# A change to a kernel

A Trainium2 kernel in raw Bass for eight cores. Each change is traced through the code before it is run; then its result is given, and at the end why.

## The inputs

From the reference program:

~~~python
D_MODEL = 1024
BATCH = 1
SEQ = 512
DEPTH = 1
CHUNK = 64
EPS = 1e-6
NEG_INF = -1e30
SSD_EXPAND = 2
D_SSD = SSD_EXPAND * D_MODEL
SSD_HEAD_DIM = 64
SSD_HEADS = D_SSD // SSD_HEAD_DIM
SSD_GROUPS = 4
SSD_STATE = 128
CONV_K = 4
CONV_DIM = D_SSD + 2 * SSD_GROUPS * SSD_STATE
ATTN_HEAD_DIM = 64
ATTN_HEADS = D_MODEL // ATTN_HEAD_DIM
ATTN_KV_HEADS = 4
ROPE_DIM = ATTN_HEAD_DIM // 4
ROPE_THETA = 500000.0
IDX_HEADS = 8
IDX_DIM = 64
DSA_MAX_TOPK = 256
QBLOCK = 128
IN_SIZES = (D_SSD, CONV_DIM, SSD_HEADS,
            ATTN_HEADS * ATTN_HEAD_DIM, ATTN_KV_HEADS * ATTN_HEAD_DIM, ATTN_KV_HEADS * ATTN_HEAD_DIM,
            IDX_HEADS * IDX_DIM, IDX_DIM, IDX_HEADS,
            D_MODEL, D_MODEL)
IN_DIM = sum(IN_SIZES)
PEER_HEADS = 8
PEER_TOPK = 16
N_KEYS = 128
N_EXPERTS = N_KEYS * N_KEYS
PEER_DKEY = 128
PEER_BLOCK = 128
kernel_name = "hybrid_ssd_dsa_peer_adaln_block"
~~~

The reference program's inputs, by name, type and shape, before any split over the cores:

~~~text
x: float32 [1, 512, 1024]
c: float32 [1, 1024]
positions: int32 [1, 512]
w_ada: float32 [1, 1024, 6144]
b_ada: float32 [1, 6144]
g_norm1: float32 [1, 1024]
g_norm2: float32 [1, 1024]
w_in: float32 [1, 1024, 9320]
conv_w: float32 [1, 4, 3072]
conv_b: float32 [1, 3072]
dt_bias: float32 [1, 32]
a_log: float32 [1, 32]
d_skip: float32 [1, 32]
g_ssd: float32 [1, 2048]
q_norm_g: float32 [1, 64]
k_norm_g: float32 [1, 64]
w_ssd_br: float32 [1, 2048, 1024]
w_attn_br: float32 [1, 1024, 1024]
w_out: float32 [1, 1024, 1024]
w_peer_q: float32 [1, 1024, 1024]
peer_subkeys: float32 [1, 8, 2, 128, 64]
peer_u: float32 [1, 16384, 1024]
peer_v: float32 [1, 16384, 1024]
~~~

## The kernel

This version passes the check below. Parts that the changes do not touch are left out, as marked.

~~~python
from contextlib import ExitStack
from itertools import islice
import numpy as np
import concourse.bass as bass
from concourse import mybir
P = 128
CORES = 8
T, D = 512, 1024
OWN = T // CORES
OWN0 = T - OWN
NT, NK = T // P, D // P
EPS = 1e-6
BIG = 1e30
SSD_H, SSD_P, SSD_G, SSD_N = 32, 64, 4, 128
D_SSD = SSD_H * SSD_P
NY = D_SSD // P
GH = SSD_H // SSD_G
NX = (D_SSD + 2 * SSD_G * SSD_N) // P
CONV_K = 4
AH, KVH, DH = 16, 4, 64
HH = AH // 2
IH = 8
TOPK = 128
ROT = 8
ROPE_THETA = 500000.0
PH, PK, NKEYS = 8, 16, 128
QH = PH // 2
C_Z, C_XS, C_B, C_C, C_DT = 0, 2048, 4096, 4608, 5120
C_Q, C_K, C_QI, C_KI, C_WI, C_G = 5152, 6176, 6688, 7200, 7264, 7272
NSMALL = SSD_H + DH + IH
CW = 512
UW = 1024
RING = 8
AC = 512
THIRD = 2 * D
SLOTS = QH * PK
TWO_PI = 2 * np.pi
# ... lines 38 to 40 left out
MAGIC = 12582912.0
PI_F = 3.1415925
OWN_PRODUCTS = ("z0", "z1", "gs", "ga")
ROW_TILES = (3, 8, 12)
FIRST_ROUNDS = 5
ATTN0 = 6
TP_BANK = (2, 3, 4, 5, 6, 4, 5, 6, 7)
OUT_UNITS = [(n, j) for n in range(2) for j in (0, 2, 1, 3)]
# ... lines 49 to 56 left out
    tiles = iter([("b", j) for j in range(4)] + [(f"xs{b}", j) for b in range(SSD_G) for j in range(4)])
# ... lines 58 to 65 left out
SIDE = [("br_a", 7), ("out", OUT_UNITS[0][1]), ("out", OUT_UNITS[1][1])]
ALL_UNITS = unit_names()
UNITS = [u for u in ALL_UNITS if u not in SIDE]
UNIT_AT = {n: i for i, n in enumerate(UNITS)}
VEC_ORDER = {u: i for i, u in enumerate(u for u in UNITS if u[0] == "ada0")}
ROW_ORDER = {u: i for i, u in enumerate(u for u in UNITS if u[0] == "row")}
SPLIT = {u: i for i, u in enumerate(u for u in UNITS if u[0] == "b" or u[0].startswith("xs"))}
PE_UNITS = [u for u in ALL_UNITS if u not in SPLIT and u not in VEC_ORDER and u not in ROW_ORDER]
LAST = {u[0]: u for u in PE_UNITS}
PE_ORDER = {u: i for i, u in enumerate(u for u in PE_UNITS if LAST[u[0]] != u)}
class Steps:
    def __init__(self, eng, sem):
        self.eng, self.sem, self.n = eng, sem, 0
    def __call__(self, ins):
        ins.then_inc(self.sem, 1)
        self.n += 1
        return ins
    def wait(self, behind=0):
        if self.n > behind:
            self.eng.wait_ge(self.sem, self.n - behind)
def build(nc, A):
    F, R, U32, I32 = mybir.dt.float32, mybir.dt.float32r, mybir.dt.uint32, mybir.dt.int32
    ALU, ACT, AX = mybir.AluOpType, mybir.ActivationFunctionType, mybir.AxisListType
    BASE = 16512
    KB = 1024
    def at(name, shape, kb, dt=F):
        return nc.alloc_sbuf_tensor_at(name, shape, dt, offset=BASE + int(kb * KB))
    cpos = [64 * KB]
    def const(name, shape, dt=F):
        n = 4 * int(np.prod(shape[1:]))
        t = nc.alloc_sbuf_tensor_at(name, shape, dt, offset=BASE + cpos[0])
        cpos[0] += (n + 31) // 32 * 32
        assert cpos[0] <= 85 * KB, name
        return t
    hTh, hTl = at("hTh", [P, NK, T], 0, R), at("hTl", [P, NK, T], 16, R)
    ring = at("ring", [P, RING, UW], 32)
    ident, ones, tri, after = const("ident", [P, P]), const("ones", [P, P]), const("tri", [P, P]), const("after", [P, P])
# ... lines 103 to 114 left out
    wS, eacs = const("wS", [P, NT, SSD_H]), const("eacs", [P, SSD_H // 2])
    wi = const("wi", [P, IH // 2])
    side0 = nc.alloc_sbuf_tensor_at("side0", [P, UW], F, offset=BASE + cpos[0])
    dt, ad, w_small = const("dt", [P, NT, SSD_H]), const("ad", [P, NT, SSD_H]), const("w_small", [P, NK, NSMALL])
    sm = const("sm", [P, 96])
    xT = at("xT", [P, NK, T], 85)
# ... lines 121 to 139 left out
    kiT = at("kiT", [P, T], 175)
    qT = at("qT", [P, HH // 2, P], 173)
    qiT = at("qiT", [P, 2, P], 177)
    mb = at("mb", [P, T], 180)
    y = at("y", [P, D_SSD // 2], 182)
    z = at("z", [P, D_SSD // 2], 186)
    rr = at("rr", [P, SSD_H, OWN], 182)
    gs, ga = at("gs", [P, CW], 190), at("ga", [P, CW], 192)
    attn = at("attn", [P, HH * DH], 194)
    cacC = at("cacC", [P, SSD_G, OWN], 190)
    cC = at("cC", [P, SSD_G, OWN], 206)
    cbm = at("cbm", [P, SSD_G, OWN], 192)
    hsq = at("hsq", [P, NT * KVH + HH, DH], 196)
    rot = at("rot", [P, 4, 32, ROT], 202)
    spl = at("spl", [P, 4, P], 141)
    rl = at("rl", [P, 4, T], 149)
    sco, work = at("sco", [P, T], 196), at("work", [P, T], 198)
    selm, eqm, cum = at("selm", [P, T], 200), at("eqm", [P, T], 202), at("cum", [P, T], 204)
    pm, pexp, pts = at("pm", [P, 2, T], 196), at("pexp", [P, 2, T], 200), at("pts", [P, 2, NT, P], 109)
    ytmp, ysq = at("ytmp", [P, CW], 204), at("ysq", [P, CW], 204)
# ... lines 160 to 182 left out
    NB, OVER_RING = len(row_kb), len(row_kb) - RING
    ctx = ExitStack()
    with ctx:
        bank = [ctx.enter_context(nc.psum_tensor(f"bank{i}", [P, 512], F)) for i in range(8)]
        def sem(name):
            return ctx.enter_context(nc.semaphore(name))
# ... lines 189 to 194 left out
        late_in, row_mm, row_out, row_added = sem("late_in"), sem("row_mm"), sem("row_out"), sem("row_added")
        row_scaled, msh_done, h_scaled, h_hi = sem("row_scaled"), sem("msh_done"), sem("h_scaled"), sem("h_hi")
        h_lo, w_hi, w_lo = sem("h_lo"), sem("w_hi"), sem("w_lo")
        sq_done, sq_pair, ssq_done, mean_done = sem("sq_done"), sem("sq_pair"), sem("ssq_done"), sem("mean_done")
        root_done, h_ready = sem("root_done"), sem("h_ready")
        kv_done, kv_out, small_done, small_out = sem("kv_done"), sem("kv_out"), sem("small_done"), sem("small_out")
        qi_done, qi_out, q_done, q_out = sem("qi_done"), sem("qi_out"), sem("q_done"), sem("q_out")
        rope_arg, rope_done, k_ready, q_ready = sem("rope_arg"), sem("rope_done"), sem("k_ready"), sem("q_ready")
        dt_in, sp_act, sp_ln, ad_done = sem("dt_in"), sem("sp_act"), sem("sp_ln"), sem("ad_done")
        c_done, c_first, c_conv, c_ready = sem("c_done"), sem("c_first"), sem("c_conv"), sem("c_ready")
        tile_done, tile_first, conv_done, silu_done = sem("tile_done"), sem("tile_first"), sem("conv_done"), sem("silu_done")
        rr_done, suf_done, suf_exp, seg_done, seg_exp = sem("rr_done"), sem("suf_done"), sem("suf_exp"), sem("seg_done"), sem("seg_exp")
        cb_done, m_done, w_done = sem("cb_done"), sem("m_done"), sem("w_done")
        tp_done, tp_out = sem("tp_done"), sem("tp_out")
        ix_done, rl_done, ixs_done, fold_done, ixm_done = sem("ix_done"), sem("rl_done"), sem("ixs_done"), sem("fold_done"), sem("ixm_done")
        xt_done, xt_out, st_done, st_out, yo_done, y_out = sem("xt_done"), sem("xt_out"), sem("st_done"), sem("st_out"), sem("yo_done"), sem("y_out")
        own_done, own_out = sem("own_done"), sem("own_out")
        s_done, negmax, exp_done, pt_done = sem("s_done"), sem("negmax"), sem("exp_done"), sem("pt_done")
        pt_out, pv_done, attn_done = sem("pt_out"), sem("pv_done"), sem("attn_done")
# ... lines 214 to 224 left out
        block = ctx.enter_context(nc.Block())
        N_FIRST, N_CONSTS, N_LATE = 3, 16, 7
        product_done = {"kv": (kv_done, NT), "qi": (qi_done, 1), "q": (q_done, 1), "c": (c_done, 1),
                        "br_s": (brs_done, 1), "br_a": (bra_done, 1), "out": (o_done, 1)}
        for b, name in enumerate(OWN_PRODUCTS):
            product_done[name] = (own_done, b + 1)
        def unit(u):
            return side[SIDE.index(u)][:] if u in SIDE else ring[:, UNIT_AT[u] % RING]
        def wait_unit(eng, u):
            if u in SIDE:
                eng.wait_ge(side_in, 16 * len(SIDE))
                return
            i = UNIT_AT[u]
            eng.wait_ge(unit_in[i % RING], 16 * (i // RING + 1))
        def lo_hi(t, h):
            return t[64 * h:64 * h + 64]
        @block.sync
        def _(sp):
# ... lines 243 to 258 left out
            for k in range(0, NK, 4):
                sp.dma_start(xT[:, k:k + 4], x3[:, k:k + 4]).then_inc(x_in[k // 4], 16)
            for i in range(4):
                load(i)
# ... lines 263 to 274 left out
            def half_rows(t, n, r, done):
                for h in range(2):
                    sp.dma_start(lo_hi(t, h), A[n][2 * r + h:2 * r + h + 1, :].partition_broadcast(64)).then_inc(done, 16)
            half_rows(gssd, "g_ssd", 0, consts_in)
            half_rows(gt1, "b_rows", 0, consts_in)
# ... lines 280 to 302 left out
        def _(pool):
# ... lines 304 to 323 left out
            def low_part(u):
                m = SPLIT[u]
                pool.wait_ge(w_hi, m + 1)
                pool.tensor_tensor(wlo[m % 2][:], unit(u), whi[:, m % 2].bitcast(F), ALU.subtract).then_inc(w_lo, 1)
            for k in range(NK):
                pool.wait_ge(h_scaled, k + 1)
                pool.wait_ge(msh_done, k + 1)
                pool.tensor_tensor(xT[:, k], xT[:, k], msh[:, k % 2], ALU.add).then_inc(h_ready, 1)
            for k in range(NK):
                pool.wait_ge(h_hi, k + 1)
                pool.tensor_tensor(hTl[:, k], xT[:, k], hTh[:, k].bitcast(F), ALU.subtract).then_inc(h_lo, 1)
            for u in UNITS:
                if u in SPLIT:
                    low_part(u)
                elif u in ROW_ORDER:
                    row, k = u[1] // NK, u[1] % NK
                    if k == 0:
# ... lines 341 to 343 left out
                        else:
                            pool.wait_ge(mod_mm, NK // 2)
                        pool.tensor_scalar(ada[:], unit(u), cT[:, 0:1], 0.0, ALU.mult, ALU.add).then_inc(row_added, 1)
                    else:
                        pool.wait_ge(row_scaled, ROW_ORDER[u] - row)
                        pool.wait_ge(row_added, ROW_ORDER[u])
                        pool.tensor_tensor(ada[:], ada[:], unit(u), ALU.add).then_inc(row_added, 1)
            for n in range(2 * SLOTS):
                s = n % SLOTS
# ... lines 353 to 366 left out
        def _(act):
# ... lines 368 to 370 left out
            for k in range(NK):
                if k % 4 == 0:
                    act.wait_ge(x_in[k // 4], 16)
                act.activation(xsq[:, k], xT[:, k], ACT.Square).then_inc(sq_done, 1)
            act.wait_ge(consts_made, 1)
            act.wait_ge(ssq_done, 1)
            act.activation(rms[:, 0], bank[7][:], ACT.Sqrt, scale=1.0 / D, bias=eps[:]).then_inc(root_done, 1)
            def high_part(u):
                m = SPLIT[u]
                wait_unit(act, u)
                if m >= 2:
                    act.wait_ge(tile_done, m - 1)
                act.activation(whi[:, m % 2], unit(u), ACT.Copy).then_inc(w_hi, 1)
            tile_unit = list(SPLIT)
            for k in range(NK):
                act.wait_ge(mod_out, k // 2 + 1)
                if k >= 2:
                    act.wait_ge(h_ready, k - 1)
                act.activation(msh[:, k % 2], mask[:], ACT.Copy, scale=mod[:, k, 0:1]).then_inc(msh_done, 1)
            for k in range(NK):
                act.wait_ge(h_ready, k + 1)
                act.activation(hTh[:, k], xT[:, k], ACT.Copy).then_inc(h_hi, 1)
            act.activation(own_h[:], xT[:, :, OWN0:], ACT.Copy).then_inc(h_hi, 1)
            act.wait_ge(rope_arg, 2)
            act.activation(cosT[:], cosT[:], ACT.Sin).then_inc(rope_done, 1)
            act.activation(sinT[:], sinT[:], ACT.Sin).then_inc(rope_done, 1)
            for t in range(NT):
                act.wait_ge(kv_done, t + 1)
                act.activation(kk[:, t, 0:KVH].rearrange("p h d -> p (h d)"), bank[t][:, 0:256], ACT.Copy).then_inc(kv_out, 1)
                act.activation(vt[:, t], bank[t][:, 256:512], ACT.Copy).then_inc(kv_out, 1)
            sm4 = bank[4][:, 0:NT * 96].rearrange("p (t c) -> p t c", t=NT)
            act.wait_ge(small_done, 1)
            act.activation(dt[:], sm4[:, :, 0:SSD_H], ACT.Copy).then_inc(small_out, 1)
            act.activation(kk[:, :, KVH], sm4[:, :, SSD_H:96], ACT.Copy).then_inc(small_out, 1)
            act.wait_ge(mean_done, 1)
            act.activation(sm[:, 32:48], sm[:, 0:16], ACT.Sqrt).then_inc(root_done, 1)
            act.wait_ge(qi_done, 1)
            act.activation(qq[:, HH:].rearrange("p h d -> p (h d)"), bank[5][:, 0:256], ACT.Copy).then_inc(qi_out, 1)
            act.activation(wi[:], bank[5][:, 256:260], ACT.Copy, scale=float(IH ** -0.5)).then_inc(qi_out, 1)
            act.wait_ge(dt_in, 1)
            act.activation(spl[:, 0], spl[:, 1], ACT.Exp, scale=-1.0).then_inc(sp_act, 1)
            act.activation(alog[:], alog[:], ACT.Exp).then_inc(sp_act, 1)
            act.wait_ge(sp_ln, 1)
            act.activation(spl[:, 2], spl[:, 2], ACT.Ln).then_inc(sp_act, 1)
            act.wait_ge(q_done, 1)
            act.activation(qq[:, 0:HH].rearrange("p h d -> p (h d)"), bank[6][:], ACT.Copy).then_inc(q_out, 1)
            act.wait_ge(mean_done, 2)
            act.activation(sm[:, 48:56], sm[:, 16:24], ACT.Sqrt).then_inc(root_done, 1)
            high_part(tile_unit[0])
            high_part(tile_unit[1])
            act.wait_ge(c_done, 1)
            for f in range(SSD_G):
                m = NX - SSD_G + f
                act.activation(cacC[:, f], bank[7][:, f * P + 64:f * P + P], ACT.Identity, scale=convw[:, m, 3:4],
                               bias=convb[:, m:m + 1]).then_inc(c_first, 1)
            def first_tap(n):
                m = NY + n if n < 4 else n - 4
                act.wait_ge(tile_done, n + 1)
                if n >= 2:
                    act.wait_ge(silu_done, n - 1)
                act.activation(cacc[:, n % 2], bank[n % 2][:], ACT.Identity, scale=convw[:, m, 3:4],
                               bias=convb[:, m:m + 1]).then_inc(tile_first, 1)
                if 0 < n < len(tile_unit) - 2:
                    high_part(tile_unit[n + 2])
            def silu(n):
                act.wait_ge(conv_done, n + 1)
                if n >= 6:
                    act.wait_ge(xt_done, n - 5)
                act.activation(bT[:, n] if n < 4 else xsl[:, n % 2], cacc[:, n % 2], ACT.Silu).then_inc(silu_done, 1)
            tp_dst = [kT[:, 0], kT[:, 1], kiT[:], qT[:].rearrange("p j c -> p (j c)"), qiT[:].rearrange("p j c -> p (j c)")]
            tp_dst += [btok[:, k].rearrange("p g n -> p (g n)") for k in range(NT)]
            def tp_evac(n):
                act.wait_ge(tp_done, n + 1)
                w = 256 if n == 4 else 512
                act.activation(tp_dst[n], bank[TP_BANK[n]][:, 0:w], ACT.Copy).then_inc(tp_out, 1)
            for n in range(3):
                tp_evac(n)
            act.wait_ge(c_conv, SSD_G)
            act.activation(cC[:], cacC[:], ACT.Silu).then_inc(c_ready, 1)
            first_tap(0)
# ... lines 451 to 459 left out
                silu(n)
            def scaled_row(j):
                if j % NK:
                    wait_unit(act, ("row", j))
                    act.activation(unit(("row", j)), unit(("row", j)), ACT.Copy, scale=cT[:, j % NK:j % NK + 1]).then_inc(row_scaled, 1)
            scaled_row(1)
            act.wait_ge(suf_done, 1)
            act.activation(wS[:, 0:3].rearrange("p t h -> p (t h)"), bank[2][:, 0:96], ACT.Exp).then_inc(suf_exp, 1)
            act.activation(wS[0:64, 3], bank[2][0:64, 96:128], ACT.Exp).then_inc(suf_exp, 1)
            act.activation(eacs[:], bank[3][:, 0:16], ACT.Exp).then_inc(suf_exp, 1)
            act.wait_ge(ixs_done, 1)
            for g in range(SSD_G):
                act.wait_ge(seg_done, g + 1)
                act.activation(mT[64:128, GH * g:GH * g + GH].rearrange("p h l -> p (h l)"), bank[4 + g][64:128, :],
                               ACT.Exp).then_inc(seg_exp, 1)
            def state_copy(g):
                act.wait_ge(st_done, g + 1)
                if g:
                    act.wait_ge(yo_done, g)
                act.activation(st[:], bank[5][:], ACT.Copy).then_inc(st_out, 1)
            def y_square(g):
                p0 = slice(64 * (g // 2), 64 * (g // 2) + 64)
                act.wait_ge(yz_done, g + 1)
                if g:
                    act.wait_ge(ysq_done, g)
                act.activation(ysq[p0], y[p0, CW * (g % 2):CW * (g % 2) + CW], ACT.Square,
                               accum_out=sm[p0, 64 + g:65 + g]).then_inc(ysq_done, 1)
            def y_sqrt(g):
                p0 = slice(64 * (g // 2), 64 * (g // 2) + 64)
                act.wait_ge(ysq_done, g + 1)
                act.activation(sm[p0, 72 + g:73 + g], sm[p0, 64 + g:65 + g], ACT.Sqrt, scale=1.0 / CW, bias=eps[p0]).then_inc(root_done, 1)
            def y_transposed(g):
                act.wait_ge(yt_done, g + 1)
                act.activation(yT[:, 4 * g:4 * g + 4].rearrange("p j t -> p (j t)"), bank[6][:, 0:256], ACT.Copy).then_inc(yt_out, 1)
            def own_product(i):
                dst = (z[:, 0:CW], z[:, CW:], gs[:], ga[:])[i]
                act.wait_ge(own_done, i + 1)
                act.activation(dst, bank[3][:], ACT.Silu if i < 2 else ACT.Sigmoid).then_inc(own_out, 1)
            for t in range(NY):
# ... lines 499 to 505 left out
                if a == HH + 1:
                    act.wait_ge(quarters_done, 1)
                    act.activation(attnT[:].rearrange("p j c -> p (j c)"), bank[4][:], ACT.Copy).then_inc(quarters_out, 1)
                if t and t % 4 == 0:
                    own_product(t // 4 - 1)
# ... lines 511 to 516 left out
                if 0 <= a < HH:
                    act.wait_ge(pt_done, a + 1)
                    if a >= 2:
                        act.wait_ge(pv_done, a - 1)
                    act.activation(pts[:, a % 2].rearrange("p t c -> p (t c)"), bank[4][:], ACT.Copy).then_inc(pt_out, 1)
                if t >= 5 and t % 4 == 1:
                    state_copy((t - 5) // 4)
# ... lines 524 to 535 left out
            for i in range(2):
                act.wait_ge(quarters_done, 2 + i)
                act.activation(mgT[:, 2 * i:2 * i + 2].rearrange("p j c -> p (j c)"), bank[(5, 3)[i]][:, 256 * i:256 * i + 256],
                               ACT.Copy).then_inc(quarters_out, 1)
            for i in range(2):
                act.wait_ge(x1_done, i + 1)
# ... lines 542 to 545 left out
            for i in range(2):
                act.wait_ge(quarters_done, 4 + i)
                act.activation(h2T[:, 2 * i:2 * i + 2].rearrange("p j c -> p (j c)"), bank[(5, 7)[i]][:, 256 * i:256 * i + 256],
                               ACT.Copy).then_inc(quarters_out, 1)
            for j in range(QH):
                act.wait_ge(pq_done, j + 1)
                act.activation(pq[:, j * P:(j + 1) * P], bank[j][:, 0:P], ACT.Copy).then_inc(pq_out, 1)
                act.wait_ge(pqt_done, j + 1)
                act.activation(pqT[:, j], bank[4 + j % 2][:, 0:P], ACT.Copy).then_inc(pqt_out, 1)
                act.wait_ge(sc_done, j + 1)
                act.activation(sc[:, j, 0], bank[6][:, 0:NKEYS], ACT.Copy).then_inc(sc_out, 1)
                act.activation(sc[:, j, 1], bank[7][:, 0:NKEYS], ACT.Copy).then_inc(sc_out, 1)
            act.wait_ge(h2f_done, 1)
            for h in range(2):
                act.activation(h2[:, CW * h:CW * h + CW], bank[h][:], ACT.Copy).then_inc(h2_out, 1)
            def best_exp(j):
                act.wait_ge(idx_ready, 2 * j + 2)
                act.activation(gex[:, PK * j:PK * j + PK], sv[:, j], ACT.Exp, bias=gsm[:, j, 0:1],
                               accum_out=gsm[:, j, 1:2]).then_inc(gexp_done, 1)
            def gelu(j):
                act.wait_ge(dot_done, PK * j + PK)
                act.activation(gel[:, PK * j:PK * j + PK], dots[:, PK * j:PK * j + PK], ACT.Gelu).then_inc(gelu_done, 1)
# ... lines 568 to 579 left out
        def _(dve):
            step = Steps(dve, dve_step)
            def do(ins):
                step(ins)
                step.wait()
# ... lines 585 to 603 left out
            def h_tiles(n):
                ks = slice(2 * n, 2 * n + 2)
                dve.wait_ge(mod_mm, n + 1)
                do(dve.tensor_tensor(mod[:, ks], bank[5 + n % 2][:, 0:4].rearrange("p (k i) -> p k i", i=2), bada[:, ks], ALU.add))
                dve.sem_inc(mod_out, 1)
                do(dve.scalar_tensor_tensor(a1[:, ks], mod[:, ks, 1], 1.0, g1[:, ks], ALU.add, ALU.mult))
                for k in (2 * n, 2 * n + 1):
                    dve.scalar_tensor_tensor(xT[:, k], xT[:, k], a1[:, k:k + 1], rms[:, 1], ALU.mult, ALU.mult).then_inc(h_scaled, 1)
            dve.wait_ge(cond_done, 1)
            ada_unit(0, 0)
# ... lines 614 to 643 left out
            NKH = NT * KVH
# ... lines 645 to 661 left out
            def rope(blocks):
# ... lines 663 to 673 left out
                step.wait()
            dve.wait_ge(kv_out, 2 * NT)
            head_norm([(kk[:, t, 0:KVH], KVH * t) for t in range(NT)], 0, NKH, kg)
            dve.wait_ge(rope_done, 2)
# ... lines 678 to 687 left out
            do(dve.scalar_tensor_tensor(r_, w_, -1.0, v_, ALU.add, ALU.add))
            dve.sem_inc(sp_ln, 1)
            dve.wait_ge(sp_act, 3)
            do(dve.tensor_tensor(w_, w_, v_, ALU.add))
            do(dve.tensor_tensor(w_, w_, u_, ALU.mult))
            do(dve.reciprocal(r_, r_))
            do(dve.tensor_tensor(w_, w_, r_, ALU.mult))
            do(dve.scalar_tensor_tensor(dt[:], dt[:], 0.0, w_, ALU.max, ALU.add))
            do(dve.tensor_tensor(dt[:], dt[:], maskt[:].unsqueeze(2).to_broadcast([P, NT, SSD_H]), ALU.mult))
            do(dve.scalar_tensor_tensor(ad[:], dt[:], -1.0, alog[:].unsqueeze(1).to_broadcast([P, NT, SSD_H]), ALU.mult, ALU.mult))
            dve.sem_inc(ad_done, 1)
            dve.tensor_tensor(rr[64:128], tri[64:128, 64:128].unsqueeze(1).to_broadcast([64, SSD_H, OWN]),
                              ad[64:128, 3].unsqueeze(2).to_broadcast([64, SSD_H, OWN]), ALU.mult).then_inc(rr_done, 1)
            dve.wait_ge(q_out, 1)
            head_norm([(qq[:, 0:HH], NKH)], NKH, HH, qg)
            dve.wait_ge(qi_out, 2)
            rope([(qq[:], NT, (KVH + 1) * NT)])
            dve.sem_inc(q_ready, 1)
            for f in range(SSD_G):
                m = NX - SSD_G + f
                dve.wait_ge(c_first, SSD_G)
                for k in range(1, CONV_K):
                    ins = dve.scalar_tensor_tensor(cacC[:, f], bank[7][:, f * P + 64 - k:f * P + P - k],
# ... lines 711 to 715 left out
            def conv(n):
                m = NY + n if n < 4 else n - 4
                dve.wait_ge(tile_first, n + 1)
                for k in range(1, CONV_K):
                    ins = dve.scalar_tensor_tensor(cacc[:, n % 2, k:], bank[n % 2][:, 0:T - k], convw[:, m, 3 - k:4 - k],
                                                   cacc[:, n % 2, k:], ALU.mult, ALU.add)
                    if k < CONV_K - 1:
                        do(ins)
                    else:
                        ins.then_inc(conv_done, 1)
            def index_scores():
                for n in range(4):
                    dve.wait_ge(rl_done, n + 1)
                    if n == 0:
                        ins = dve.tensor_scalar(sco[:], rl[:, 0], wi[:, 0:1], None, ALU.mult)
                    else:
                        ins = dve.scalar_tensor_tensor(sco[:], rl[:, n], wi[:, n:n + 1], sco[:], ALU.mult, ALU.add)
                    do(ins)
                dve.sem_inc(ixs_done, 1)
            def index_mask():
                dve.wait_ge(fold_done, 1)
                do(dve.tensor_tensor(sco[:], bank[6][:], mask[:], ALU.mult))
                dve.sem_inc(ixm_done, 1)
                do(dve.tensor_scalar(work[:], mask[:], -1.0, BIG, ALU.add, ALU.mult))
                do(dve.tensor_tensor(sco[:], sco[:], work[:], ALU.add))
            def top_rounds(a, b):
                for r in range(a, b):
                    src = sco if r == 0 else work
                    do(dve.max(sm[:, 0:8], src[:]))
                    if r < TOPK // 8 - 1:
                        do(dve.match_replace(work[:], sm[:, 0:8], src[:], -3e38))
            def select():
                do(dve.tensor_scalar(selm[:], sco[:], sm[:, 7:8], 0.0, ALU.is_gt, ALU.add, accum_out=sm[:, 8:9]))
                do(dve.tensor_scalar(eqm[:], sco[:], sm[:, 7:8], None, ALU.is_equal))
                do(dve.tensor_tensor_scan(cum[:], eqm[:], eqm[:], 0.0, ALU.add, ALU.max))
                do(dve.tensor_scalar(sm[:, 9:10], sm[:, 8:9], -1.0, float(TOPK), ALU.mult, ALU.add))
                do(dve.scalar_tensor_tensor(cum[:], cum[:], sm[:, 9:10], eqm[:], ALU.is_le, ALU.mult))
                do(dve.tensor_tensor(selm[:], selm[:], cum[:], ALU.add))
                do(dve.tensor_scalar(mb[:], selm[:], -1.0, BIG, ALU.add, ALU.mult))
                do(dve.tensor_scalar(eqm[:], mask[:], -1.0, BIG, ALU.add, ALU.mult))
                do(dve.tensor_tensor(mb[:], mb[:], eqm[:], ALU.min))
            def mod_row(row, b, n):
                dve.wait_ge(row_mm, n)
                dve.tensor_tensor(row[:], bank[b][:], row[:], ALU.add).then_inc(row_out, 1)
            conv(0)
            index_scores()
            conv(1)
            conv(2)
            index_mask()
            top_rounds(0, 2)
            conv(3)
            top_rounds(2, FIRST_ROUNDS)
            dve.wait_ge(suf_exp, 3)
            step(dve.tensor_tensor(wS[:, 0:3], wS[:, 0:3], dt[:, 0:3], ALU.mult))
            step(dve.tensor_tensor(wS[0:64, 3], wS[0:64, 3], dt[0:64, 3], ALU.mult))
            step(dve.tensor_copy(wS[64:128, 3], dt[64:128, 3]))
            step.wait()
            dve.sem_inc(w_done, 1)
            def own_pairs():
                dve.wait_ge(cb_done, 1)
                do(dve.tensor_tensor(cbm[64:128], bank[2][64:128, P:P + SSD_G * OWN].rearrange("p (g l) -> p g l", g=SSD_G),
                                     tri[64:128, 64:128].unsqueeze(1).to_broadcast([64, SSD_G, OWN]), ALU.mult))
                for g in range(SSD_G):
                    dve.wait_ge(seg_exp, g + 1)
                    m8 = mT[64:128, GH * g:GH * g + GH]
                    dve.tensor_tensor(m8, m8, cbm[64:128, g].unsqueeze(1).to_broadcast([64, GH, OWN]), ALU.mult).then_inc(m_done, 1)
# ... lines 782 to 797 left out
            def group(g):
                p0 = slice(64 * (g // 2), 64 * (g // 2) + 64)
                return p0, slice(CW * (g % 2), CW * (g % 2) + CW), [sm[p0, c + g:c + g + 1] for c in (64, 68, 72, 76)]
            def y_in(g):
                p0, c, _ = group(g)
                q = g % 2
                dve.wait_ge(yo_done, g + 1)
                do(dve.tensor_tensor(ytmp[p0].rearrange("p (h d) -> p h d", d=SSD_P), bank[5][p0].rearrange("p (h d) -> p h d", d=SSD_P),
                                     eacs[p0, GH * q:GH * q + GH].unsqueeze(2).to_broadcast([64, GH, SSD_P]), ALU.mult))
                do(dve.tensor_tensor(y[p0, c], bank[6][p0], ytmp[p0], ALU.add))
                dve.sem_inc(y_out, 1)
                dve.wait_ge(own_out, q + 1)
                dve.tensor_tensor(y[p0, c], y[p0, c], z[p0, c], ALU.mult).then_inc(yz_done, 1)
            def y_norm(g):
                p0, c, (ss, ms, rt, rs) = group(g)
                dve.wait_ge(root_done, g + 4)
                do(dve.reciprocal(rs, rt))
                dve.scalar_tensor_tensor(y[p0, c], y[p0, c], rs, gssd[p0, c], ALU.mult, ALU.mult).then_inc(yn_done, 1)
            def attention_out():
                dve.wait_ge(exp_done, HH)
                do(dve.reciprocal(sm[:, 32:40], sm[:, 24:32]))
                dve.wait_ge(pv_done, HH)
                dve.tensor_tensor(attn[:].rearrange("p (e j d) -> p e j d", e=2, j=4), bank[7][:].rearrange("p (e j d) -> p e j d", e=2, j=4),
                                  sm[:, 32:40].rearrange("p (j e) -> p e j", e=2).unsqueeze(3).to_broadcast([P, 2, 4, DH]),
                                  ALU.mult).then_inc(attn_done, 1)
# ... lines 823 to 912 left out
            def products(j):
                if j == 0:
                    dve.wait_ge(h2_out, 2)
                for s in range(PK * j, PK * j + PK):
                    dve.wait_ge(row_in[s % NB], 16 * (s // NB + 1))
                    r = rows[s % NB][:]
                    dve.tensor_tensor_reduce(out=r, in0=r, in1=h2[:], scale=1.0, scalar=0.0, op0=ALU.mult, op1=ALU.add,
                                             accum_out=dots[:, s:s + 1]).then_inc(dot_done, 1)
            def weights(j):
                c = slice(PK * j, PK * j + PK)
                dve.wait_ge(gexp_done, j + 1)
                do(dve.reciprocal(gsm[:, j, 2:3], gsm[:, j, 1:2]))
                dve.wait_ge(gelu_done, j + 1)
                dve.scalar_tensor_tensor(coef[:, c], gel[:, c], gsm[:, j, 2:3], gex[:, c], ALU.mult, ALU.mult).then_inc(coef_done, 1)
# ... lines 927 to 942 left out
        def _(pe):
# ... lines 944 to 948 left out
            def mod_row(r, b):
                pe.wait_ge(row_added, NK * (r + 1))
                for h in range(2):
                    ins = pe.matmul(lo_hi(bank[b], h), ones[:, 0:64], ada[:, CW * h:CW * h + CW], start=True, stop=True)
                ins.then_inc(row_mm, 1)
            def free(name, j, ins):
                ins.then_inc(product_done[name][0] if LAST[name] == (name, j) else unit_used, 1)
            def pair(name, j, units, lhs, b, width=CW):
                wait_unit(pe, (name, j))
                n = UW // (2 * width)
                w = unit((name, j)).rearrange("p (k h c) -> p k h c", k=n, h=2)
                for a in range(n):
                    k = n * (j % units) + a
                    for h in range(2):
                        ins = pe.matmul(lo_hi(b, h)[:, 0:width], lhs(k), w[:, a, h], start=(k == 0), stop=(k == n * units - 1))
                free(name, j, ins)
            own = lambda k: xT[:, k, OWN0:T]
            def mod_cols(n):
                pe.wait_ge(ada_used, 4 * n + 4)
                if n >= 2:
                    pe.wait_ge(mod_out, n - 1)
                for i in range(4):
                    ins = pe.matmul(bank[5 + n % 2][:, i:i + 1], acc[:, n % 2, i * P:(i + 1) * P], ones[:, 0:1], start=True, stop=True)
                ins.then_inc(mod_mm, 1)
            mod_cols(0)
            for k in range(NK):
                if k % 2 and k + 1 < NK:
                    mod_cols(k // 2 + 1)
                wait_unit(pe, ("kv", k // 2))
                w = unit(("kv", k // 2)).rearrange("p (k c) -> p k c", k=2)
                pe.wait_ge(h_ready, k + 1)
# ... lines 980 to 992 left out
            for h in range(2):
                for k in range(NK):
                    pe.matmul(lo_hi(bank[5], h)[:, 256:260], own(k), w_small[:, k, 96 + 4 * h:100 + 4 * h],
                              start=(k == 0), stop=(k == NK - 1))
            for j in range(4):
                pair("qi", j, 4, own, bank[5], 256)
            for j in range(8):
                pair("q", j, 8, own, bank[6])
            pe.wait_ge(root_done, 1)
            for f in range(SSD_G):
                wait_unit(pe, ("c", f))
                w = unit(("c", f)).rearrange("p (k c) -> p k c", k=NK)
                for k in range(NK):
                    ins = pe.matmul(bank[7][:, f * P + 60:(f + 1) * P], w[:, k], xT[:, k, OWN0 - 4:T], start=(k == 0), stop=(k == NK - 1))
                free("c", f, ins)
            def tile(n):
                if n >= 2:
                    pe.wait_ge(conv_done, n - 1)
                if n == 0:
                    pe.wait_ge(h_lo, NK)
                pe.wait_ge(w_lo, n + 1)
                hi, lo = (w.rearrange("p (k c) -> p k c", k=NK) for w in (whi[:, n % 2], wlo[n % 2][:]))
                for k in range(NK):
                    for i, (w, a) in enumerate(((hi, hTh), (hi, hTl), (lo, hTh))):
                        ins = pe.matmul(bank[n % 2][:], w[:, k], a[:, k], start=(k == 0 and i == 0), stop=(k == NK - 1 and i == 2))
                ins.then_inc(tile_done, 1)
            def prep_t(n):
                o = bank[TP_BANK[n]]
                if n == 2:
                    for t in range(NT):
                        for e in range(2):
                            ins = pe.matmul(lo_hi(o, e)[:, t * P:(t + 1) * P], kk[:, t, KVH], ident[:], start=True, stop=True)
                elif n < 5:
                    for i in range((4, 4, 0, 4, 2)[n]):
                        src = kk[:, i, 2 * n:2 * n + 2] if n < 2 else qq[:, 2 * i:2 * i + 2] if n == 3 else qq[:, HH + 2 * i:HH + 2 * i + 2]
                        ins = pe.transpose(o[:, i * P:(i + 1) * P], src.rearrange("p h d -> p (h d)"), ident[:])
                else:
                    pe.wait_ge(seg_exp, n - 4)
                    for g in range(SSD_G):
                        ins = pe.transpose(o[:, g * P:(g + 1) * P], bT[:, g, (n - 5) * P:(n - 4) * P], ident[:])
                ins.then_inc(tp_done, 1)
            pe.wait_ge(kv_out, 2 * NT)
            pe.wait_ge(small_out, 2)
            pe.wait_ge(k_ready, 1)
            for n in range(3):
                prep_t(n)
            tile(0)
            pe.wait_ge(q_ready, 1)
            pe.wait_ge(qi_out, 2)
            prep_t(3)
            prep_t(4)
            pe.wait_ge(tp_out, 5)
            for n in range(4):
                e = slice(64 * (n % 2), 64 * (n % 2) + 64)
                for h in range(2):
                    ins = pe.matmul(lo_hi(bank[2 + n], h), qiT[e, n // 2, 64 * h:64 * h + 64], kiT[e], start=True, stop=True)
                ins.then_inc(ix_done, 1)
            tile(1)
            pe.wait_ge(c_conv, SSD_G)
            pe.wait_ge(rl_done, 4)
            tile(2)
            pe.wait_ge(ixs_done, 1)
            pe.matmul(bank[6][:], fold[:], sco[:], start=True, stop=True).then_inc(fold_done, 1)
            tile(3)
            pe.wait_ge(ad_done, 1)
            for t in range(NT):
                rows_, o = (64 if t == 3 else P), bank[2][0:64 if t == 3 else P, SSD_H * t:SSD_H * t + SSD_H]
                for u in range(t, NT):
                    n = 64 if u == 3 else P
                    pe.matmul(o, (after if u == t else ones)[0:n, 0:rows_], ad[0:n, u], start=(u == t), stop=(u == NT - 1))
            for h in range(2):
                ins = pe.matmul(lo_hi(bank[3], h)[:, 0:16], tri[64:128, 64:128], ad[64:128, 3, 16 * h:16 * h + 16],
                                start=True, stop=True)
            ins.then_inc(suf_done, 1)
            pe.wait_ge(rr_done, 1)
            pe.wait_ge(ixm_done, 1)
            for g in range(SSD_G):
                pe.matmul(bank[4 + g][64:128, :], after[64:128, 64:128], rr[64:128, GH * g:GH * g + GH].rearrange("p h l -> p (h l)"),
                          start=True, stop=True).then_inc(seg_done, 1)
            def x_t(n):
                pe.wait_ge(silu_done, 4 + n + 1)
                if n:
                    pe.wait_ge(xt_out, n)
                else:
                    pe.wait_ge(m_done, 1)
                for t in range(NT):
                    ins = pe.transpose(bank[2][:, t * P:(t + 1) * P], xsl[:, n % 2, t * P:(t + 1) * P], ident[:])
                ins.then_inc(xt_done, 1)
            def state(g):
                pe.wait_ge(xt_out, 4 * g + 4)
                if g:
                    pe.wait_ge(y_out, g)
                else:
                    pe.wait_ge(tp_out, 9)
                for t in range(NT):
                    n = 64 if t == 3 else P
                    ins = pe.matmul(bank[5][:], btok[0:n, t, g], xdec[0:n, t], start=(t == 0), stop=(t == NT - 1))
                ins.then_inc(st_done, 1)
# ... lines 1091 to 1103 left out
            def y_t(g):
                p0 = slice(64 * (g // 2), 64 * (g // 2) + 64)
                pe.wait_ge(yn_done, g + 1)
                for f in range(4):
                    c = CW * (g % 2) + P * f
                    ins = pe.transpose(bank[6][:, OWN * f:OWN * f + OWN], y[p0, c:c + P], ident[p0, p0])
                ins.then_inc(yt_done, 1)
            def scores(n):
                if n:
                    pe.wait_ge(pt_out, n)
                else:
                    pe.wait_ge(tp_out, 9)
                e = slice(64 * (n % 2), 64 * (n % 2) + 64)
                for h in range(2):
                    ins = pe.matmul(lo_hi(bank[4], h), qT[e, n // 2, 64 * h:64 * h + 64], kT[e, h], start=True, stop=True)
                ins.then_inc(s_done, 1)
            def weights_t(n):
                pe.wait_ge(exp_done, n + 1)
                for t in range(NT):
                    ins = pe.transpose(bank[4][:, t * P:(t + 1) * P], pexp[:, n % 2, t * P:(t + 1) * P], ident[:])
                ins.then_inc(pt_done, 1)
            def values(n):
                pe.wait_ge(pt_out, n + 1)
                e, j = n % 2, n // 2
                for h in range(2):
                    o = lo_hi(bank[7], h)[:, (4 * e + j) * DH:(4 * e + j + 1) * DH]
                    kv = 2 * h + e
                    for t in range(NT):
                        ins = pe.matmul(o, pts[:, n % 2, t, 64 * h:64 * h + 64], vt[:, t, kv * DH:(kv + 1) * DH],
                                        start=(t == 0), stop=(t == NT - 1))
                ins.then_inc(pv_done, 1)
            def quarters(o, src, js=range(4)):
                for j in js:
                    ins = pe.transpose(o[:, j * P:(j + 1) * P], src[:, j * P:(j + 1) * P], ident[:])
                ins.then_inc(quarters_done, 1)
            def by_quarter(x):
                return lambda k: x[:, k % 4, 64 * (k // 4):64 * (k // 4) + 64]
            for t in range(NY):
                a, g = t - ATTN0, (t - 5) // 4
                if 0 <= a < HH:
                    scores(a)
                tile(4 + t)
                if t == 0:
                    pe.wait_ge(silu_done, 4)
                    pe.wait_ge(c_ready, 1)
                    pe.wait_ge(suf_exp, 3)
                    for i in range(SSD_G):
                        ins = pe.matmul(bank[2][64:128, P + i * OWN:P + (i + 1) * OWN], bT[:, i, OWN0:T], cC[:, i], start=True, stop=True)
                    ins.then_inc(cb_done, 1)
                if t == 1:
                    for n in range(5, 9):
                        prep_t(n)
                if 0 <= a < HH:
                    weights_t(a)
                if t >= 5 and t % 4 == 1:
# ... lines 1159 to 1214 left out
            def query(j, i):
                wait_unit(pe, ("pq", 2 * j + i))
                w = unit(("pq", 2 * j + i)).rearrange("p (k h c) -> p k h c", k=4, h=2)
                for a in range(4):
                    k = 4 * (a // 2) + 2 * i + a % 2
                    for h in range(2):
                        ins = pe.matmul(lo_hi(bank[j], h)[:, 0:P], by_quarter(h2T)(k), w[:, a, h], start=(k == 0), stop=(k == NK - 1))
                if i:
                    ins.then_inc(pq_done, 1)
            def query_t(j):
                pe.wait_ge(pq_out, j + 1)
                pe.transpose(bank[4 + j % 2][:, 0:P], pq[:, j * P:(j + 1) * P], ident[:]).then_inc(pqt_done, 1)
            def key_scores(j):
                pe.wait_ge(pqt_out, j + 1)
                if j:
                    pe.wait_ge(sc_out, 2 * j)
                for e in range(2):
                    k = slice(64 * e, 64 * e + 64)
                    for h in range(2):
                        ins = pe.matmul(lo_hi(bank[6 + e], h)[:, 0:NKEYS], pqT[k, j, 64 * h:64 * h + 64], subk[k, QH * h + j],
                                        start=True, stop=True)
                ins.then_inc(sc_done, 1)
# ... lines 1237 to 1265 left out
def lay_out(inp):
    a = {k: np.asarray(v) for k, v in inp.items()}
    col = lambda v: np.ascontiguousarray(v.reshape(-1, P).T)
    w_in = a["w_in"][0]
    def block(w):
        return [w[256 * j:256 * j + 256].reshape(2, P, CW).transpose(1, 0, 2).reshape(P, UW) for j in range(NK // 2)]
    def tiles(w):
        return [w[:, P * j:P * j + P].reshape(NK, P, P).transpose(1, 0, 2).reshape(P, UW) for j in range(4)]
    def pair(lo, hi):
        width = lo.shape[1]
        n = UW // (2 * width)
        w = np.stack([lo, hi], axis=1)
        return [w[n * P * j:n * P * (j + 1)].reshape(n, P, 2, width).transpose(1, 0, 2, 3).reshape(P, UW)
                for j in range(w.shape[0] // (n * P))]
    def halves(w):
        n = w.shape[1] // 2
        return pair(w[:, :n], w[:, n:])
    order = [4 * e + j for j in range(4) for e in range(2)]
    wq = w_in[:, C_Q:C_Q + AH * DH].reshape(D, 2, HH, DH)[:, :, order].reshape(D, AH * DH)
    cols = lambda c, n=CW: w_in[:, c:c + n]
    parts = {"kv": block(cols(C_K)), "qi": halves(cols(C_QI)), "q": halves(wq), "c": tiles(cols(C_C)), "b": tiles(cols(C_B)),
             "gs": halves(cols(C_G, D)), "ga": halves(cols(C_G + D, D)), "br_s": halves(a["w_ssd_br"][0]),
             "br_a": halves(a["w_attn_br"][0]), "out": [u for i in range(2) for u in pair(*(a["w_out"][0][:, c + 256 * i:c + 256 * i + 256] for c in (0, CW)))]}
    heads = a["w_peer_q"][0].reshape(2, 2, 2, P, 2, QH, P).transpose(5, 1, 3, 0, 2, 4, 6)
    parts["pq"] = [heads[j, i].reshape(P, UW) for j in range(QH) for i in range(2)]
    for b in range(SSD_G):
        parts[f"xs{b}"] = tiles(cols(C_XS + CW * b))
    for i in range(2):
        parts[f"z{i}"] = pair(cols(C_Z + CW * i), cols(C_Z + D + CW * i))
    w_ada = a["w_ada"][0]
# ... lines 1296 to 1317 left out
        at = np.zeros(T, pos.dtype)
# ... lines 1319 to 1327 left out
def kernel(**inputs):
    import concourse.bacc as bacc
    from concourse.bass_utils import run_bass_kernel_spmd
    maps = lay_out(inputs)
    nc = bacc.Bacc("TRN2", target_bir_lowering=False, num_devices=CORES)
    aps = {n: nc.dram_tensor(n, v.shape, mybir.dt.from_np(v.dtype), kind="ExternalInput").ap() for n, v in maps[0].items()}
    aps["out"] = nc.dram_tensor("out", (P, CW), mybir.dt.float32, kind="ExternalOutput").ap()
    build(nc, aps)
    r = run_bass_kernel_spmd(nc, maps, core_ids=list(range(CORES)))
    outs = [r.results[c]["out"].reshape(2, OWN, CW).transpose(1, 0, 2).reshape(OWN, D) for c in range(CORES)]
    return np.ascontiguousarray(np.concatenate(outs))[None]
~~~

## The check

Each version is built for the chip and then run in the instruction-level simulator with its race detector on. The run must end, and the outputs must be finite and agree with the reference within bounds. A version can fail by a data race, a semaphore race, a deadlock, NaN or inf, wrong values, a read of memory that it has not written, or a refusal by the build. The simulator fills memory that was never written with NaN and refuses most reads of bytes that still belong to an earlier tile.

## Change 1, to the kernel above

~~~diff
--- before.py
+++ after.py
@@ -146,7 +146,9 @@
     rr = at("rr", [P, SSD_H, OWN], 182)
     gs, ga = at("gs", [P, CW], 190), at("ga", [P, CW], 192)
     attn = at("attn", [P, HH * DH], 194)
+    ctok = at("ctok", [P, CW], 192)
     cacC = at("cacC", [P, SSD_G, OWN], 190)
+    adz = at("adz", [P, 2 * NT - 1, SSD_H], 202)
     cC = at("cC", [P, SSD_G, OWN], 206)
     cbm = at("cbm", [P, SSD_G, OWN], 192)
     hsq = at("hsq", [P, NT * KVH + HH, DH], 196)
@@ -201,6 +203,7 @@
         qi_done, qi_out, q_done, q_out = sem("qi_done"), sem("qi_out"), sem("q_done"), sem("q_out")
         rope_arg, rope_done, k_ready, q_ready = sem("rope_arg"), sem("rope_done"), sem("k_ready"), sem("q_ready")
         dt_in, sp_act, sp_ln, ad_done = sem("dt_in"), sem("sp_act"), sem("sp_ln"), sem("ad_done")
+        ctok_out, c_tp = sem("ctok_out"), sem("c_tp")
         c_done, c_first, c_conv, c_ready = sem("c_done"), sem("c_first"), sem("c_conv"), sem("c_ready")
         tile_done, tile_first, conv_done, silu_done = sem("tile_done"), sem("tile_first"), sem("conv_done"), sem("silu_done")
         rr_done, suf_done, suf_exp, seg_done, seg_exp = sem("rr_done"), sem("suf_done"), sem("suf_exp"), sem("seg_done"), sem("seg_exp")
@@ -414,11 +417,13 @@
             act.activation(spl[:, 2], spl[:, 2], ACT.Ln).then_inc(sp_act, 1)
             act.wait_ge(q_done, 1)
             act.activation(qq[:, 0:HH].rearrange("p h d -> p (h d)"), bank[6][:], ACT.Copy).then_inc(q_out, 1)
+            act.wait_ge(c_done, 1)
+            act.activation(ctok[:], bank[1][:], ACT.Copy).then_inc(ctok_out, 1)
             act.wait_ge(mean_done, 2)
             act.activation(sm[:, 48:56], sm[:, 16:24], ACT.Sqrt).then_inc(root_done, 1)
             high_part(tile_unit[0])
             high_part(tile_unit[1])
-            act.wait_ge(c_done, 1)
+            act.wait_ge(c_tp, 1)
             for f in range(SSD_G):
                 m = NX - SSD_G + f
                 act.activation(cacC[:, f], bank[7][:, f * P + 64:f * P + P], ACT.Identity, scale=convw[:, m, 3:4],
@@ -466,7 +471,8 @@
             act.wait_ge(suf_done, 1)
             act.activation(wS[:, 0:3].rearrange("p t h -> p (t h)"), bank[2][:, 0:96], ACT.Exp).then_inc(suf_exp, 1)
             act.activation(wS[0:64, 3], bank[2][0:64, 96:128], ACT.Exp).then_inc(suf_exp, 1)
-            act.activation(eacs[:], bank[3][:, 0:16], ACT.Exp).then_inc(suf_exp, 1)
+            for h in range(2):
+                act.activation(lo_hi(eacs, h), lo_hi(bank[3], h)[:, 96 + 16 * h:112 + 16 * h], ACT.Exp).then_inc(suf_exp, 1)
             act.wait_ge(ixs_done, 1)
             for g in range(SSD_G):
                 act.wait_ge(seg_done, g + 1)
@@ -694,7 +700,10 @@
             do(dve.tensor_tensor(w_, w_, r_, ALU.mult))
             do(dve.scalar_tensor_tensor(dt[:], dt[:], 0.0, w_, ALU.max, ALU.add))
             do(dve.tensor_tensor(dt[:], dt[:], maskt[:].unsqueeze(2).to_broadcast([P, NT, SSD_H]), ALU.mult))
+            step(dve.memset(adz[:, NT - 1:], 0.0))
             do(dve.scalar_tensor_tensor(ad[:], dt[:], -1.0, alog[:].unsqueeze(1).to_broadcast([P, NT, SSD_H]), ALU.mult, ALU.mult))
+            step(dve.tensor_copy(adz[:, 0:NT - 1], ad[:, 0:NT - 1]))
+            do(dve.tensor_copy(adz[0:64, NT - 1], ad[0:64, NT - 1]))
             dve.sem_inc(ad_done, 1)
             dve.tensor_tensor(rr[64:128], tri[64:128, 64:128].unsqueeze(1).to_broadcast([64, SSD_H, OWN]),
                               ad[64:128, 3].unsqueeze(2).to_broadcast([64, SSD_H, OWN]), ALU.mult).then_inc(rr_done, 1)
@@ -765,7 +774,7 @@
             top_rounds(0, 2)
             conv(3)
             top_rounds(2, FIRST_ROUNDS)
-            dve.wait_ge(suf_exp, 3)
+            dve.wait_ge(suf_exp, 4)
             step(dve.tensor_tensor(wS[:, 0:3], wS[:, 0:3], dt[:, 0:3], ALU.mult))
             step(dve.tensor_tensor(wS[0:64, 3], wS[0:64, 3], dt[0:64, 3], ALU.mult))
             step(dve.tensor_copy(wS[64:128, 3], dt[64:128, 3]))
@@ -999,12 +1008,14 @@
             for j in range(8):
                 pair("q", j, 8, own, bank[6])
             pe.wait_ge(root_done, 1)
-            for f in range(SSD_G):
-                wait_unit(pe, ("c", f))
-                w = unit(("c", f)).rearrange("p (k c) -> p k c", k=NK)
-                for k in range(NK):
-                    ins = pe.matmul(bank[7][:, f * P + 60:(f + 1) * P], w[:, k], xT[:, k, OWN0 - 4:T], start=(k == 0), stop=(k == NK - 1))
-                free("c", f, ins)
+            pe.wait_ge(kv_out, 4)
+            for j in range(NK // 2):
+                wait_unit(pe, ("c", j))
+                w = unit(("c", j)).rearrange("p (k c) -> p k c", k=2)
+                for a in range(2):
+                    k = 2 * j + a
+                    ins = pe.matmul(bank[1][:], xT[:, k, T - P:T], w[:, a], start=(k == 0), stop=(k == NK - 1))
+                free("c", j, ins)
             def tile(n):
                 if n >= 2:
                     pe.wait_ge(conv_done, n - 1)
@@ -1036,6 +1047,10 @@
             pe.wait_ge(k_ready, 1)
             for n in range(3):
                 prep_t(n)
+            pe.wait_ge(ctok_out, 1)
+            for f in range(SSD_G):
+                ins = pe.transpose(bank[7][:, f * P:(f + 1) * P], ctok[:, f * P:(f + 1) * P], ident[:])
+            ins.then_inc(c_tp, 1)
             tile(0)
             pe.wait_ge(q_ready, 1)
             pe.wait_ge(qi_out, 2)
@@ -1055,13 +1070,11 @@
             pe.matmul(bank[6][:], fold[:], sco[:], start=True, stop=True).then_inc(fold_done, 1)
             tile(3)
             pe.wait_ge(ad_done, 1)
-            for t in range(NT):
-                rows_, o = (64 if t == 3 else P), bank[2][0:64 if t == 3 else P, SSD_H * t:SSD_H * t + SSD_H]
-                for u in range(t, NT):
-                    n = 64 if u == 3 else P
-                    pe.matmul(o, (after if u == t else ones)[0:n, 0:rows_], ad[0:n, u], start=(u == t), stop=(u == NT - 1))
+            for u in range(NT):
+                pe.matmul(bank[2][:, 0:P], (ones if u else after)[:], adz[:, u:u + NT].rearrange("p t h -> p (t h)"),
+                          start=(u == 0), stop=(u == NT - 1))
             for h in range(2):
-                ins = pe.matmul(lo_hi(bank[3], h)[:, 0:16], tri[64:128, 64:128], ad[64:128, 3, 16 * h:16 * h + 16],
+                ins = pe.matmul(lo_hi(bank[3], h)[:, 0:P], tri[64:128, 64:128], ad[64:128].rearrange("p t h -> p (t h)"),
                                 start=True, stop=True)
             ins.then_inc(suf_done, 1)
             pe.wait_ge(rr_done, 1)
@@ -1146,7 +1159,7 @@
                 if t == 0:
                     pe.wait_ge(silu_done, 4)
                     pe.wait_ge(c_ready, 1)
-                    pe.wait_ge(suf_exp, 3)
+                    pe.wait_ge(suf_exp, 4)
                     for i in range(SSD_G):
                         ins = pe.matmul(bank[2][64:128, P + i * OWN:P + (i + 1) * OWN], bT[:, i, OWN0:T], cC[:, i], start=True, stop=True)
                     ins.then_inc(cb_done, 1)
@@ -1283,7 +1296,7 @@
     order = [4 * e + j for j in range(4) for e in range(2)]
     wq = w_in[:, C_Q:C_Q + AH * DH].reshape(D, 2, HH, DH)[:, :, order].reshape(D, AH * DH)
     cols = lambda c, n=CW: w_in[:, c:c + n]
-    parts = {"kv": block(cols(C_K)), "qi": halves(cols(C_QI)), "q": halves(wq), "c": tiles(cols(C_C)), "b": tiles(cols(C_B)),
+    parts = {"kv": block(cols(C_K)), "qi": halves(cols(C_QI)), "q": halves(wq), "c": block(cols(C_C)), "b": tiles(cols(C_B)),
              "gs": halves(cols(C_G, D)), "ga": halves(cols(C_G + D, D)), "br_s": halves(a["w_ssd_br"][0]),
              "br_a": halves(a["w_attn_br"][0]), "out": [u for i in range(2) for u in pair(*(a["w_out"][0][:, c + 256 * i:c + 256 * i + 256] for c in (0, CW)))]}
     heads = a["w_peer_q"][0].reshape(2, 2, 2, P, 2, QH, P).transpose(5, 1, 3, 0, 2, 4, 6)
~~~

### Trace

**Step 1. The hunks in order.**
- Layout: `ctok` [P,512] fp32 at 192 KB; `adz` [P,7,32] fp32 at 202 KB.
- Semaphores: `ctok_out` and `c_tp` are new.
- ACT: copies bank 1 to `ctok` after `c_done`; the first tap now waits on `c_tp`.
- ACT: the `eacs` exponent becomes two 64-partition instructions, so `suf_exp` ends at 4.
- DVE: memset of `adz[:, 3:]`, then copies of `ad` into blocks 0 to 3.
- DVE: waits for `suf_exp` 4.
- PE: the C product goes to bank 1, tokens stationary, four K-blocks of two.
- PE: four transposes of `ctok` into bank 7, then `c_tp`.
- PE: suffix sums become four matmuls of N=128 from `adz[:, u:u+4]`; bank 3 gets 128 columns per half.
- PE: waits for `suf_exp` 4.
- Host: `"c"` is laid out by `block`.

**Step 2. Is the C product the same?** `block` packs rows 256j to 256j+255 as [P,2,512]. The PE views it as `(k c)` with k=2 and uses k=2j+a: 0,1 at j=0, 4,5 at j=2, 6,7 at j=3. Start falls at k=0 and stop at k=7. The stationary operand `xT[:, k, T - P:T]` has 128 columns, and the output has 128 token rows and 512 channels, exactly one 2 KiB bank. After the transposes, channel tile f sits at `f*P:(f+1)*P`, with token 448 at column 64. The tap reads `f*P+64:f*P+P`, and the conv reads back to `f*P+61`, which is now a written column. Four units are still freed, with the last on `c_done`. The mapping agrees.

**Step 3. Can bank 1 still be in use?** It held kv tile 1. ACT increments `kv_out` twice per tile, in order, so 4 means both copies of tiles 0 and 1 are complete; `pe.wait_ge(kv_out, 4)` covers it. The next PE writer of bank 1 is `tile(1)`, after `pe.wait_ge(ctok_out, 1)`. Bank 7 was read by the `rms` square root, and `pe.wait_ge(root_done, 1)` precedes the transposes. ACT reads bank 7 only after `c_tp`.

**Step 4. Could ACT and PE wait on each other?** ACT reaches `c_done` after `q_out`; PE issues q and then c with nothing between them but `root_done` 1 and `kv_out` 4, both earlier on ACT. PE then needs `kv_out` 8, `small_out` 2 and `k_ready`. ACT's part is past, and DVE gives `k_ready` from kk before the q section. PE transposes and gives `c_tp`. ACT meanwhile waits on `mean_done` 2, which DVE produces after `q_out`, and splits two weight units. `tp_evac` comes later on ACT, but PE writes banks 2, 3 and 4 for n=0..2 without needing it. No printed cycle appears.

**Step 5. Does `ctok` share live bytes?** It spans 192 to 194 KB. `cbm` starts at 192 and `ga` fills 192 to 194. `cbm` is written after `cb_done`, which PE posts in the t=0 trip, behind the transposes in PE order; by the TensorE page of the Trainium skill matmuls complete in program order. `ga` is written later still, by `own_product(3)`. `cacC` spans 190 to 191. This place is sound on the printed lines.

**Step 6. Is the shifted-window sum right if `adz` is intact?** Output block t gets `adz[:, u + t]`. At u=0 it is `after` on tile t; at u=1 `ones` on tile t+1; at u=3 only t=0 meets tile 3, while t=1, 2, 3 meet blocks 4, 5, 6. The old code summed u from t to 3, so blocks 4, 5, 6 must be zero. The memset clears blocks 3 to 6 on all partitions, and `do(...ad...)` waits for it before the copy into `adz[0:64, 3]`, so rows 64 to 127 of block 3 stay zero, as the old 64-row bound required. The final `do` waits for both copies before `ad_done`.

**Step 7. Does bank 3 give the right `eacs`?** Columns are (t h), so tile 3's heads start at 96. Half h reads `96 + 16*h` to `112 + 16*h`, on its own 64 partitions. That equals the old `ad[..., 3, 16h:16h+16]`. `suf_exp` now receives 1+1+2=4, and both printed waits ask for 4.

**Step 8. What else lives at 202 KB between the write and the read?** `adz` is 7·32·4 = 896 bytes, from 202 KB to 202 KB + 896. `hsq` is 24·64·4 = 6144 bytes from 196 KB, ending exactly at 202 KB, so the q `head_norm` does not touch it. `eqm` and `pexp` cover it, but `eqm` belongs to `select` and `pexp` to attention, both after the suffix section. That leaves `rot = at("rot", [P, 4, 32, ROT], 202)`: four planes of 32·8·4 = 1024 bytes, the first lying over all of `adz`.

**Step 9. When is `rot` written?** The DVE order is: `adz` filled, `ad_done`, `rr`, `wait_ge(q_out, 1)`, `head_norm`, `wait_ge(qi_out, 2)`, then `rope([(qq[:], NT, (KVH + 1) * NT)])`, then `q_ready`. Thus the q rotation follows the fill. The body of `rope` is partly left out. The printed shape and call give its indices closely: kk has 5 heads in each of 4 tiles, 20 in all, and qq has 8+4 = 12. The tuple's last member is 20, and 20+12 = 32, the head extent of `rot`. No other printed buffer has that extent. The reading is therefore that qq's temporaries occupy heads 20 to 31 of each plane.

**Step 10. Which bytes of `adz` does that reach?** Head 20 starts at 20·32 = 640 bytes; `adz` block 5 starts at 5·128 = 640 bytes. Heads 20 to 23 cover block 5, and heads 24 to 27 cover block 6. Blocks 0 to 4 survive. The two zero blocks become rotation products of q.

**Step 11. Does PE read before or after?** PE executes `pe.wait_ge(q_ready, 1)` before `prep_t(3)`, well before `tile(3)` and `pe.wait_ge(ad_done, 1)`. So on every schedule it reads after the rotation. At u=2, block t=3 adds `ones` times block 5; at u=3, t=2 adds block 5 and t=3 adds block 6. Columns 64 to 127 of bank 2 carry sums over 128 partitions of unrelated values. ACT exponentiates them into `wS` for tile 2 and the first 64 rows of tile 3, which weight the SSD state.

**Step 12. Race, NaN or wrong numbers?** The fill and the rotation are both on DVE with completed steps between, and `q_ready` orders the rotation before the PE read. All bytes are written, so neither a race nor unwritten memory follows. Heads 20 to 27 are normalised q heads, of moderate size; signed sums of them should stay below fp32 exponent overflow, though a coherent sum could be large.

**Step 13. Weighing.** The C path, banks and semaphore counts close. The overlap of `adz` with `rot` is met on every schedule, resting on the inferred index in `rope`. The forecast is finite but wrong SSD weights for tiles 2 and 3; overflow to inf is the lesser possibility.

Verdict before the run: it gives wrong values (chance of passing: 12 in 100).

### Result

The version read memory that it had not written, or went out of bounds.

~~~text
RuntimeError: Attempt to read data for sbuf tensor adz_123 (id: 80) accessed memory that's potentially conflicting with
  - rot_127 (line 92, 
~~~

## Trying a fix

Steps 8 to 11 found it: `rot_127` is the q rotation's buffer at 202 KB, and `adz_123` (id 80) is read after it. The message is cut after "line 92,", within the rot entry. `adz` needs bytes untouched from fill to suffix sums; dead `w_small` provides them.

~~~diff
--- before.py
+++ after.py
@@ -116,4 +116,5 @@
     wi = const("wi", [P, IH // 2])
     side0 = nc.alloc_sbuf_tensor_at("side0", [P, UW], F, offset=BASE + cpos[0])
+    adz = nc.alloc_sbuf_tensor_at("adz", [P, 2 * NT - 1, SSD_H], F, offset=BASE + cpos[0] + 2 * 4 * NT * SSD_H)
     dt, ad, w_small = const("dt", [P, NT, SSD_H]), const("ad", [P, NT, SSD_H]), const("w_small", [P, NK, NSMALL])
     sm = const("sm", [P, 96])
@@ -149,5 +150,4 @@
     ctok = at("ctok", [P, CW], 192)
     cacC = at("cacC", [P, SSD_G, OWN], 190)
-    adz = at("adz", [P, 2 * NT - 1, SSD_H], 202)
     cC = at("cC", [P, SSD_G, OWN], 206)
     cbm = at("cbm", [P, SSD_G, OWN], 192)
~~~

`dt` and `ad` take 1024 bytes, so `adz` starts where `w_small` does and fills 896 of its 3328 bytes. The last printed `w_small` reads precede `qi_done`, which ACT awaits before `sp_act`, which DVE awaits before the memset. `side0` must already wait for `dt`, read after `suf_exp`. The constant total stays equal. A left-out alias or late `w_small` read is the main risk. Chance of passing: 86 in 100.

The patched version passed the check.

The run confirms that `adz` is no longer refused and that the outputs stay within bounds; the patched version was not run on a chip. It cures the fault by moving `adz`, adds no wait, and keeps every part of the change. The forecast's "`side0` must already wait for `dt`" rests on left-out lines: a reasonable inference, not a printed fact. Nor do printed lines show that no left-out one reads `w_small` late.

## Why change 1 failed

The deciding rule comes from the stated check and the message: most reads of bytes last written under another tensor's name are refused. Before the change PE took the suffix sums from `ad` itself, whose bytes among the printed tensors only `side0` shares, and nothing printed writes over it before that read; the load of `side0` stands in left-out lines. If q's heads start at 20, the first refused matmul is likely u=2.

A chip would be harmed: the code's order makes PE sum rotation products where zeros belong. The size of the error was not run.

The trace in hindsight. Step 12 went wrong: "All bytes are written, so neither a race nor unwritten memory follows." Steps 8 to 11 had reached the overlap, the order and the reader, but step 12 tested only whether the bytes held something, not under which name they were last written. The run had to stop at the read, before any value reached `wS` or an output. Step 13 carried the same error into its choice of wrong values over a refused read.

The head offset 20 in step 9 was an inference from the call. Its support, "No other printed buffer has that extent", is too wide, since `rr` also has 32 heads, though those are SSD heads. The sizes 6144, 896 and 640 in steps 8 and 10 recount correctly.

To carry over. When a new fixed-address buffer shares bytes with an older one, list every write under either name between its fill and its last read. If the other name writes last, this checker refuses most such reads rather than letting wrong numbers through.
